# A change to a kernel

A Trainium2 kernel in Tile. Each change is traced through the code before it is run; then its result is given, and at the end why.

## The inputs

From the reference program:

~~~python
D_MODEL = 1024
BATCH = 1
SEQ = 1024
DEPTH = 1
DEC_BATCH = 1
DEC_SEQ = 32
PAST_LEN = 256
CHUNK = 64
HEAD_DIM = 64
H_MLSTM = 4
H_FOX = 8
G_GMLP = 4
D_MLSTM = H_MLSTM * HEAD_DIM
D_FOX = H_FOX * HEAD_DIM
D_GMLP = G_GMLP * HEAD_DIM
D_MIX = D_MLSTM + D_FOX + D_GMLP
MLP_CHUNK = 128
Q_BLOCK = 128
D_FF = ((8 * D_MODEL + 3 * 256 - 1) // (3 * 256)) * 256
IN_SIZES = (D_MLSTM, D_MLSTM, D_MLSTM, D_MLSTM, H_MLSTM, H_MLSTM, D_FOX, D_FOX, D_FOX, H_FOX, D_GMLP, D_GMLP)
N_IN = 4 * D_MLSTM + 2 * H_MLSTM + 3 * D_FOX + H_FOX + 2 * D_GMLP
ALPHA = (2 * DEPTH) ** 0.25
BETA = (8 * DEPTH) ** -0.25
LN_EPS = 1e-5
HN_EPS = 1e-6
FOX_SCALE = HEAD_DIM ** -0.5
kernel_name = "hybrid_mlstm_fox_gmlp_stream_step"
_drawn_inputs = setup_inputs
def setup_inputs(seed: int = 0) -> dict:
    key = jax.random.key(seed)
    ks = jax.random.split(key, 40)
    cnt = [0]
    def nk():
        cnt[0] += 1
        return ks[cnt[0] - 1]
    def nrm(shape, s=1.0):
        return s * jax.random.normal(nk(), shape, jnp.float32)
    def uni(shape, lo, hi):
        return jax.random.uniform(nk(), shape, jnp.float32, lo, hi)
    return {
        'x_prompt': nrm((BATCH, SEQ, D_MODEL)),
        'x_sample': nrm((DEC_BATCH, DEC_SEQ, D_MODEL)),
        'cache_fox_k': nrm((DEPTH, DEC_BATCH, PAST_LEN, H_FOX, HEAD_DIM)),
        'cache_fox_v': nrm((DEPTH, DEC_BATCH, PAST_LEN, H_FOX, HEAD_DIM)),
        'cache_fox_logf': jax.nn.log_sigmoid(3.5 + nrm((DEPTH, DEC_BATCH, PAST_LEN, H_FOX))),
        'state_mlstm_C': nrm((DEPTH, DEC_BATCH, H_MLSTM, HEAD_DIM, HEAD_DIM), 0.5),
        'state_mlstm_n': nrm((DEPTH, DEC_BATCH, H_MLSTM, HEAD_DIM), 0.5),
        'state_mlstm_m': nrm((DEPTH, DEC_BATCH, H_MLSTM)),
        'c_prompt': nrm((BATCH, D_MODEL)),
        'c_sample': nrm((DEC_BATCH, D_MODEL)),
        'w_ada': nrm((DEPTH, D_MODEL, 6 * D_MODEL), 0.5 * D_MODEL ** -0.5),
        'b_ada': nrm((DEPTH, 6 * D_MODEL), 0.05),
        'w_in': nrm((DEPTH, D_MODEL, N_IN), D_MODEL ** -0.5),
        'b_mlstm_i': nrm((DEPTH, H_MLSTM), 0.1),
        'b_mlstm_f': uni((DEPTH, H_MLSTM), 3.0, 6.0),
        'mlstm_norm_g': 1.0 + nrm((DEPTH, D_MLSTM), 0.05),
        'b_fox_f': uni((DEPTH, H_FOX), 2.0, 5.0),
        'gmlp_ln_g': 1.0 + nrm((DEPTH, D_GMLP), 0.05),
        'gmlp_ln_b': nrm((DEPTH, D_GMLP), 0.05),
        'gmlp_ws': nrm((DEPTH, G_GMLP, MLP_CHUNK, MLP_CHUNK), MLP_CHUNK ** -0.5),
        'gmlp_bs': 1.0 + nrm((DEPTH, G_GMLP, MLP_CHUNK), 0.1),
        'w_o': nrm((DEPTH, D_MIX, D_MODEL), BETA * D_MIX ** -0.5),
        'ln1_g': 1.0 + nrm((DEPTH, D_MODEL), 0.05),
        'ln1_b': nrm((DEPTH, D_MODEL), 0.05),
        'w_gate': nrm((DEPTH, D_MODEL, D_FF), D_MODEL ** -0.5),
        'w_up': nrm((DEPTH, D_MODEL, D_FF), D_MODEL ** -0.5),
        'w_down': nrm((DEPTH, D_FF, D_MODEL), BETA * D_FF ** -0.5),
        'ln2_g': 1.0 + nrm((DEPTH, D_MODEL), 0.05),
        'ln2_b': nrm((DEPTH, D_MODEL), 0.05),
    }
def setup_inputs(seed=0):
    import zlib
    import numpy as np
    out = dict(_drawn_inputs(seed))
    spreads = {}
    factors = {'cache_fox_logf': 31.829, 'mlstm_norm_g': 8.0, 'gmlp_bs': 3.118}
    for name, (base, spread) in spreads.items():
        noise = np.random.default_rng([zlib.crc32(name.encode()), seed]).standard_normal(out[name].shape)
        drawn = base * np.exp(spread * noise) if base else spread * noise
        out[name] = __import__('jax').numpy.asarray(drawn.astype(out[name].dtype))
    for name, factor in factors.items():
        out[name] = (out[name] * factor).astype(out[name].dtype)
    return out
~~~

## The kernel

This version passes the check below. Parts that the changes do not touch are left out, as marked.

~~~python
from contextlib import ExitStack
import concourse.bass as bass
import concourse.tile as tile
from concourse import mybir
from concourse.masks import make_causal_mask, make_identity, make_upper_triangular
F32 = mybir.dt.float32
F32R = mybir.dt.float32r
AF = mybir.ActivationFunctionType
ALU = mybir.AluOpType
AX = mybir.AxisListType
PSUM = bass.MemoryType.PSUM
DRAM = bass.MemoryType.DRAM
P = 128
D = 1024
KT = 8
S = 1024
T = 1056
NS = 32
PAST = 256
GO = (0, 512)
GN = (512, 544)
QD = 3
MM = (((0, 256), (256, 512)), ((0, 272), (272, 544)))
LN = MM
GROUPS = ((0, 3), (3, 3), (6, 4), (10, 4), (14, 4), (18, 4))
WOB = 5
RAW = 3
WB = 3
ALPHA = 2.0 ** 0.25
LN_EPS = 1e-5
HN_EPS = 1e-6
NEG = -1e30
def f(ap):
    return ap.bitcast(F32)
class Kernel:
    def __init__(self, ctx, tc, d):
        self.ctx, self.tc, self.nc, self.d = ctx, tc, tc.nc, d
        self.n = 0
        self.phase = "start"
    def pool(self, name, bufs=1, ctx=None, **kw):
        if "space" not in kw:
            kw["reuse_waits"] = "tile"
        return (ctx or self.ctx).enter_context(self.tc.tile_pool(name=name, bufs=bufs, **kw))
    def t(self, pool, shape, dt=F32, tag=None, bufs=None):
        self.n += 1
        kw = {} if bufs is None else {"bufs": bufs}
        return pool.tile(shape, dt, tag=tag, name=f"{self.phase}_{tag}_{self.n}", **kw)
    def load(self, out, in_):
        self.nc.sync.dma_start(out, in_)
    def store(self, out, in_):
        self.nc.sync.dma_start(out, in_)
    def weights(self, src, nk, ncol, eng=None):
        nc = self.nc
        out = []
        step = min(nk, 1056 // ncol)
        for k0 in range(0, nk, step):
            w = step * ncol
            raw = self.t(self.wp, [P, 1056], F32, "raw", RAW)
            self.load(raw[:, :w], src[:, k0 * ncol:k0 * ncol + w])
            hi = self.t(self.wp, [P, 1056], F32R, "whi", WB)
            lo = self.t(self.wp, [P, 1056], F32R, "wlo", WB)
            nc.scalar.copy(hi[:, :w], raw[:, :w])
            (eng or nc.vector).tensor_tensor(lo[:, :w], raw[:, :w], f(hi[:, :w]), ALU.subtract)
            for k in range(step):
                out.append((hi[:, k * ncol:(k + 1) * ncol], lo[:, k * ncol:(k + 1) * ncol]))
        return out
    def gemm(self, ps, w, cols, xh, xl, start=True, stop=True):
        nc = self.nc
        n = len(w)
        for k in range(n):
            hi, lo = w[k][0][:, cols], w[k][1][:, cols]
            nc.tensor.matmul(ps, hi, xh(k), start=start and k == 0, stop=False)
            nc.tensor.matmul(ps, hi, xl(k), start=False, stop=False)
            nc.tensor.matmul(ps, lo, xh(k), start=False, stop=stop and k == n - 1)
    def constants(self):
# ... lines 76 to 112 left out
        nc.scalar.activation(e, self.ct, AF.Exp, scale=-1.0)
# ... lines 114 to 119 left out
        self.sf = t([72, NS], "sf")
    def ada(self, u, pool, tag, bufs, ppool, ptag):
        self.phase = "ada"
        nc = self.nc
        ps = self.t(ppool, [P, 512], F32, ptag)
        for half in range(2):
            raw = self.t(pool, [P, 1056], F32, tag, bufs)[:, :1024]
            self.load(raw, self.d["w_ada"][u, :, half * 1024:(half + 1) * 1024])
            for k in range(4):
                nc.tensor.matmul(ps[32 * k:32 * k + 32, :256], self.c32[:, 4 * half + k, :],
                                 raw[:, k * 256:(k + 1) * 256], start=half == 0, stop=half == 1)
        a = self.t(self.pada, [P, 256], F32, "adas", 2)
        nc.scalar.copy(a, ps[:, :256])
        pt = ps[:, 256:512]
        for half in range(2):
            nc.tensor.transpose(pt[:, half * P:(half + 1) * P], a[:, half * P:(half + 1) * P], self.ident)
        m = self.t(self.pada, [P, 4], F32, "adam", 2)
        nc.vector.tensor_reduce(m.rearrange("p (h j) -> p h j", h=2), pt.rearrange(
            "p (h g j) -> p h j g", h=2, g=4)[:, :, 0:2, :], AX.X, ALU.add)
        self.ada_end(u, m)
    def ada_end(self, u, po):
        for half in range(2):
            self.nc.vector.tensor_scalar(self.mod[:, u, half, :], po[:, 2 * half:2 * half + 2],
                                         self.colp[:, 2 * u + half:2 * u + half + 1],
                                         1.0 if half == 1 or u >= 16 else 0.0, ALU.add, ALU.add)
        if u >= 16:
            self.nc.vector.tensor_scalar(self.mod[:, u], self.mod[:, u], 1.0 / ALPHA, None, ALU.mult)
    def ada_late(self, u):
        self.phase = "ada"
        nc = self.nc
        acc = self.t(self.pl, [P, 256], F32, "adac0", 2)
        acs = self.t(self.pl, [P, 512], F32, "adac1", 1)
        for half in range(2):
            raw = self.t(self.pl, [P, 1024], F32, "late", 2)
            self.load(raw, self.d["w_ada"][u, :, half * 1024:(half + 1) * 1024])
            for k in range(4):
                w, c = raw[:, k * 256:(k + 1) * 256], self.cs[:, 4 * half + k, 0:1]
                if half or k:
                    nc.vector.scalar_tensor_tensor(acc, w, c, acc, ALU.mult, ALU.add)
                else:
                    nc.vector.tensor_scalar(acc, w, c, None, ALU.mult)
            nc.gpsimd.tensor_tensor(raw.rearrange("p (k e) -> p k e", k=4), raw.rearrange("p (k e) -> p k e", k=4),
                                    self.cs[:, 4 * half:4 * half + 4, 1:2].to_broadcast([P, 4, 256]), ALU.mult)
            nc.gpsimd.tensor_tensor(acs if half == 0 else raw[:, :512], raw[:, :512], raw[:, 512:], ALU.add)
        nc.gpsimd.tensor_tensor(acs, acs, raw[:, :512], ALU.add)
        nc.gpsimd.tensor_tensor(acs[:, :256], acs[:, :256], acs[:, 256:], ALU.add)
        po = self.t(self.pt, [P, 512], F32, "t")
        for half in range(2):
            for i in range(2):
                nc.tensor.matmul(po[:, 2 * half + i:2 * half + i + 1],
                                 (acs if i else acc)[:, half * P:(half + 1) * P], self.one, start=True, stop=True)
        self.ada_end(u, po)
    def modcol(self, what, k):
        u, half = {"sh1": (k, 0), "sc1": (k, 1), "sh2": (8 + k, 0), "sc2": (8 + k, 1),
                   "g1": (16 + k // 2, k % 2), "g2": (20 + k // 2, k % 2)}[what]
        return [self.mod[:, u, half, j:j + 1] for j in range(2)]
    def parts(self, c, lo, hi):
        if c == 0 or hi <= 512:
            return ((lo, hi, 0),)
        return ((lo, 512, 0), (512, hi, 1)) if lo < 512 else ((lo, hi, 1),)
    def h1(self, k):
        nc = self.nc
# ... lines 182 to 187 left out
        for g in range(2):
            hi, lo = self.h1t[g]
            src = h[:, GO[g]:GO[g] + GN[g]]
            nc.scalar.copy(hi[:, k, :], src)
            nc.vector.tensor_tensor(lo[:, k, :], src, f(hi[:, k, :]), ALU.subtract)
        nc.scalar.copy(self.hs[:, k, 0:NS], h[:, S:])
        nc.vector.tensor_tensor(self.hs[:, k, NS:], h[:, S:], f(self.h1t[1][0][:, k, 512:]), ALU.subtract)
    def h1parts(self, o, n):
        g = o // 512
        o -= GO[g]
        return [lambda k, x=x: x[:, k, o:o + n] for x in self.h1t[g]]
    def ranges(self, groups):
        return [(GO[g] + a, b - a) for g in groups for a, b in MM[g]]
    def fm_unit(self, src, evac, groups=(0, 1)):
        self.phase = "fm"
        w = self.weights(src, KT, P)
        for o, n in self.ranges(groups):
            ps = self.t(self.pg, [P, 512], F32, "g")
            self.gemm(ps[:, :n], w, slice(0, P), *self.h1parts(o, n))
            evac(o, n, ps[:, :n])
    def fm_first(self, src, evac):
        self.phase = "fm"
        parts = [(m, o, n) for o, n in ((0, 512), (512, 272), (784, 272)) for m in range(2)]
        banks = [self.t(p, [P, 512], F32, x) for p, x in
                 ((self.pg, "g"), (self.pg, "g"), (self.pg, "g"), (self.pss, "s"), (self.pss, "s"), (self.po, "o"))]
        w = None
        self.ada(0, self.p0, "araw", 7, self.pt, "t")
        for k in range(KT):
            if k < KT - 1:
                self.ada(k + 1, self.p0, "araw", 7, self.pt, "t")
            self.h1(k)
            self.phase = "fm"
            if w is None:
                w = self.weights(src, KT, 256)
            for (m, o, n), ps in zip(parts, banks):
                h, l = self.h1parts(o, n)
                self.gemm(ps[:, :n], w[k:k + 1], slice(m * P, (m + 1) * P), lambda _: h(k), lambda _: l(k),
                          start=k == 0, stop=k == KT - 1)
        for (m, o, n), ps in zip(parts, banks):
            for x in range(0, n, 272):
                y = min(n, x + 272)
                evac[m](o + x, y - x, ps[:, x:y])
    def tm_unit(self, src, ncol, evac, tiles=range(9)):
        nc = self.nc
        self.phase = "tm"
        w = self.weights(src, KT, ncol)
        for tt in tiles:
            ps = self.t(self.pg, [P, 512], F32, "g")
            for k in range(KT):
                hi, lo = w[k]
                if tt < 8:
                    xh, xl = (x(k) for x in self.h1parts(tt * P, P))
                    nc.tensor.matmul(ps[:, :ncol], xh, hi, start=k == 0, stop=False)
                    nc.tensor.matmul(ps[:, :ncol], xh, lo, start=False, stop=False)
                    nc.tensor.matmul(ps[:, :ncol], xl, hi, start=False, stop=k == 7)
                else:
                    if k:
                        nc.tensor.matmul(ps[:32, :ncol], self.hs[:, k, 0:NS], lo, start=False, stop=False)
                    nc.tensor.matmul(ps[:64, :ncol], self.hs[:, k, :], hi, start=k == 0, stop=k == 7)
                    if k == 0:
                        nc.tensor.matmul(ps[:32, :ncol], self.hs[:, k, 0:NS], lo, start=False, stop=False)
            if tt < 8:
                evac(tt, ps, P)
            else:
                tmp = self.t(self.sm, [NS, 264], F32, "tmsum", 1)
                nc.scalar.copy(tmp[:, :ncol], ps[32:64, :ncol])
                r = self.t(self.sm, [NS, 264], F32, "tmres", 1)
                nc.vector.tensor_tensor(r[:, :ncol], ps[:32, :ncol], tmp[:, :ncol], ALU.add)
                evac(tt, r, NS) if evac != self.evac_gmlp else evac(tt, r, NS, ps)
    def evac_v(self, half):
        nc = self.nc
        def evac(tt, ps, n):
            nc.vector.tensor_copy(self.G[:n, tt, 8 * half:8 * half + 8], ps[:n, 256:264])
            cols = slice(256 * half, 256 * half + 256)
            if tt == 8:
                nc.vector.tensor_copy(self.vs[:, cols], ps[:n, :256])
                self.store(self.d["o_vs"][:, cols], self.vs[:, cols])
                return
            raw = self.t(self.sm, [P, 256], F32, "traw", 2)
            nc.scalar.copy(raw, ps[:, :256])
            self.store(self.d["o_v"][tt * P:(tt + 1) * P, cols], raw)
            hl = self.t(self.sm, [P, 4, 2, 64], F32R, "vhl", 2)
            src = ps[:, :256].rearrange("p (h e) -> p h e", h=4)
            nc.vector.tensor_copy(hl[:, :, 0, :], src)
            nc.vector.tensor_tensor(hl[:, :, 1, :], src, f(hl[:, :, 0, :]), ALU.subtract)
            self.store(self.dv[:, tt, 512 * half:512 * half + 512],
                       f(hl).rearrange("p h two e -> p (h two e)"))
        return evac
    def evac_raw(self, dst):
        nc = self.nc
        def evac(tt, ps, n):
            if tt < 8:
                raw = self.t(self.sm, [P, 256], F32, "traw", 2)
                nc.scalar.copy(raw, ps[:, :256])
                self.store(dst[:, tt, :], raw)
            else:
                self.store(dst[:n, tt, :], ps[:n, :256])
        return evac
    def rstd(self, out, var, eps, sp, tag, bufs=1):
        nc = self.nc
        nc.scalar.activation(out, var, AF.Ln, bias=eps)
        nc.scalar.activation(out, out, AF.Exp, scale=-0.5)
        v = self.t(sp, list(out.shape), F32, tag, bufs)
        nc.vector.scalar_tensor_tensor(v, var, eps, out, ALU.add, ALU.mult)
        nc.vector.tensor_tensor(v, v, out, ALU.mult)
        nc.vector.tensor_scalar(v, v, -0.5, 1.5, ALU.mult, ALU.add)
        nc.vector.tensor_tensor(out, out, v, ALU.mult)
    def evac_gv(self, tt, ps, n):
        nc = self.nc
        st = self.t(self.sm, [P, 6], F32, "bst", 2)
# ... lines 298 to 307 left out
        if tt == 8:
            self.store(self.d["o_vn"], v[:n])
    def evac_qk(self, h):
        nc = self.nc
        def evac(o, n, ps):
            hi = self.t(self.sm, [P, 272], F32R, "qkh", 3)
            lo = self.t(self.sm, [P, 272], F32R, "qkl", 2)
            kr = self.t(self.sm, [P, 272], F32, "qkr", 3)
            nc.scalar.activation(hi[:, :n], ps, AF.Copy, scale=self.qsc)
            nc.vector.scalar_tensor_tensor(lo[:, :n], ps, self.qsc, f(hi[:, :n]), ALU.mult, ALU.subtract)
            nc.gpsimd.tensor_tensor(kr[:, :n], f(hi[:, :n]), f(lo[:, :n]), ALU.add)
            self.store(self.dqh[h, :, o:o + n], f(hi[:, :n]))
            self.store(self.dql[h, :, o:o + n], f(lo[:, :n]))
            self.store(self.d["o_kT"][h, :, o:o + n], kr[64:, :n])
            if o + n == T:
                nc.gpsimd.tensor_copy(self.qks[:, h, :], kr[:, n - NS:n])
        return evac
    def evac_mqk(self, i, scale):
        nc = self.nc
        def evac(o, n, ps):
            r = self.t(self.sm, [P, 272], F32, "qkr", 3)
            nc.scalar.activation(r[:, :n], ps, AF.Copy, scale=scale)
            self.store(self.dmqk[:, i, o:o + n], r[:, :n])
        return evac
    def gates(self):
        self.phase = "gates"
# ... lines 334 to 392 left out
        src = rb[0:4]
# ... lines 394 to 400 left out
        A = src
        M = tmp[1] if A is tmp[0] else tmp[0]
        m0 = t([4, 10], "m0")
# ... lines 404 to 439 left out
        ctx.close()
    def mlstm_states(self):
        nc, d = self.nc, self.d
        self.C = self.t(self.cst, [P, 2, 130], F32, "C")
        self.Cs = self.t(self.cst, [P, 2, 130], F32, "Cs")
        for x in (self.C, self.Cs):
            nc.gpsimd.memset(x, 0.0)
        for i in range(2):
            r = slice(64 * i, 64 * i + 64)
            self.load(self.Cs[r, :, 65 * i:65 * i + 64], d["state_C"][r])
            self.load(self.Cs[r, :, 65 * i + 64:65 * i + 65], d["state_n"][r].unsqueeze(2))
        self.d0c = self.t(self.cst, [P, 2, 9], F32, "d0c")
        for i in range(2):
            src = self.dd0.rearrange("(a two) j -> two a j", two=2)[i]
            self.load(self.d0c[64 * i:64 * i + 64], src.partition_broadcast(64))
        nc.scalar.activation(self.d0c, self.d0c, AF.Exp)
    def mlstm(self, j):
        self.phase = "mlstm"
        nc, mx = self.nc, self.mx
        L = P if j < 8 else NS
        C = self.C if j < 8 else self.Cs
        o = j * P
        t = lambda shape, tag, bufs=1: self.t(mx, shape, F32, tag, bufs)
        qk = t([P, 4, P], "mqk", 1)
        self.load(qk[:, :, :L], self.dmqk[:, :, o:o + L])
        qb = t([P, 2, 2, P], "mqb")
        nc.gpsimd.memset(qb, 0.0)
        for a in range(2):
            r = slice(64 * a, 64 * a + 64)
            self.load(qb[r, :, a, :L], self.dmqk[r, 0:2, o:o + L])
        v = t([P, 4, 65], "mv1", 1)
        nc.gpsimd.memset(v[:, :, 64:65], 1.0)
        self.load(v[:L, :, 0:64], self.dmv[:L, j, :].rearrange("p (h e) -> p h e", h=4))
        mo = t([P, 256], "mo", 1)
        self.load(mo[:L], self.dmo[:L, j, :])
        mb = t([P, 4, P], "mb", 1)
        self.load(mb[:L, :, :L], self.dM[:, j, :L].partition_broadcast(L))
        col = self.col[:, j]
        nc.scalar.activation(mo[:L], mo[:L], AF.Exp, scale=-1.0)
        nc.scalar.activation(mo[:L], mo[:L], AF.Ln, bias=self.one[:L])
        nc.scalar.activation(mo[:L], mo[:L], AF.Exp, scale=-1.0)
        nc.gpsimd.tensor_tensor(mo[:L], mo[:L], self.rowp[:L, 16:272], ALU.mult)
        w = t([P, 4, P], "mw")
        for h in range(4):
            nc.vector.scalar_tensor_tensor(w[:L, h, :L], mb[:L, h, :L], col[:L, 0, h:h + 1],
                                           self.maskbig[:L, :L], ALU.subtract, ALU.max)
        nc.scalar.activation(w[:L, :, :L], w[:L, :, :L], AF.Exp, scale=-1.0)
        st = self.t(self.pss, [P, 512], F32, "s")
        for i in range(2):
            nc.tensor.matmul(st[:L, 256 * i:256 * i + 256].rearrange("p (a q) -> p a q", a=2)[:, :, :L],
                             qk[:, 2 + i, :L], qb[:, i, :, :L], start=True, stop=True)
        nc.vector.tensor_tensor(w[:L, :, :L], st[:L].rearrange("p (h q) -> p h q", h=4)[:, :, :L], w[:L, :, :L], ALU.mult)
        kt = self.t(self.pt, [P, 512], F32, "t")
        for i in range(2):
            nc.tensor.transpose(kt[:L, i * P:(i + 1) * P], qk[:, 2 + i, :L], self.ident)
        kw = t([P, 4, 64], "mkw")
        nc.vector.tensor_tensor(kw[:L], kt[:L, :256].rearrange("p (h e) -> p h e", h=4),
                                col[:L, 3, :].unsqueeze(2).to_broadcast([L, 4, 64]), ALU.mult)
        nd = self.t(self.pss, [P, 512], F32, "s")
        for h in range(4):
            nc.tensor.matmul(nd[:L, 65 * h:65 * h + 65], w[:L, h, :L], v[:L, h, :], start=True, stop=True)
        tot = t([P, 4, 65], "mtot")
        if j:
            qi = self.t(self.pss, [P, 512], F32, "s")
            for i in range(2):
                nc.tensor.matmul(qi[:L, 130 * i:130 * i + 130], qk[:, i, :L], C[:, i, :], start=True, stop=True)
            nc.vector.tensor_tensor(tot[:L], qi[:L, :260].rearrange("p (h e) -> p h e", h=4),
                                    col[:L, 1, :].unsqueeze(2).to_broadcast([L, 4, 65]), ALU.mult)
            nc.vector.tensor_tensor(tot[:L], nd[:L, :260].rearrange("p (h e) -> p h e", h=4), tot[:L], ALU.add)
        else:
            nc.vector.tensor_copy(tot[:L], nd[:L, :260].rearrange("p (h e) -> p h e", h=4))
        dc = self.t(self.pss, [P, 512], F32, "s")
        for i in range(2):
            nc.tensor.matmul(dc[:, 130 * i:130 * i + 130], kw[:L, 2 * i:2 * i + 2, :].rearrange("p h e -> p (h e)"),
                             v[:L, 2 * i:2 * i + 2, :].rearrange("p h e -> p (h e)"), start=True, stop=True)
        for i in range(2):
            for a in range(2):
                r, q = slice(64 * a, 64 * a + 64), slice(65 * a, 65 * a + 65)
                s = dc[r, 130 * i + 65 * a:130 * i + 65 * a + 65]
                if j:
                    nc.vector.scalar_tensor_tensor(C[r, i, q], C[r, i, q], self.d0c[r, i, j:j + 1], s, ALU.mult, ALU.add)
                else:
                    nc.vector.tensor_copy(C[r, i, q], s)
        if j >= 7:
            oc, on = ("o_C", "o_n") if j == 7 else ("o_Cs", "o_ns")
            for a in range(2):
                r = slice(64 * a, 64 * a + 64)
                self.store(self.d[oc][r], C[r, :, 65 * a:65 * a + 64])
                self.store(self.d[on][r].unsqueeze(2), C[r, :, 65 * a + 64:65 * a + 65])
        den = t([P, 4], "mden")
        nc.vector.scalar_tensor_tensor(den[:L], tot[:L, :, 64], -1.0, tot[:L, :, 64], ALU.mult, ALU.max)
        nc.vector.tensor_tensor(den[:L], den[:L], col[:L, 2, :], ALU.max)
        nc.vector.reciprocal(den[:L], den[:L])
        bc = lambda x: x[:L].unsqueeze(2).to_broadcast([L, 4, 64])
        hm = t([P, 4, 64], "mhm")
        nc.vector.tensor_tensor(hm[:L], tot[:L, :, 0:64], bc(den), ALU.mult)
        mu = t([P, 4], "mmu")
        nc.vector.tensor_reduce(mu[:L], hm[:L], AX.X, ALU.add)
        nc.vector.tensor_scalar(mu[:L], mu[:L], 1.0 / 64, None, ALU.mult)
        nc.vector.tensor_tensor(hm[:L], hm[:L], bc(mu), ALU.subtract)
        sq = t([P, 4, 64], "msq")
        nc.scalar.activation(sq[:L], hm[:L], AF.Square)
        var = t([P, 4], "mvar")
        nc.vector.tensor_reduce(var[:L], sq[:L], AX.X, ALU.add)
        nc.vector.tensor_scalar(var[:L], var[:L], 1.0 / 64, None, ALU.mult)
        rs = t([P, 4], "mrs")
        self.rstd(rs[:L], var[:L], self.eps6[:L], mx, "mrt")
        nc.vector.tensor_tensor(hm[:L], hm[:L], bc(rs), ALU.mult)
        nc.vector.tensor_tensor(hm[:L], hm[:L], mo[:L].rearrange("p (h e) -> p h e", h=4), ALU.mult)
        self.to_mix(hm.rearrange("p h e -> p (h e)"), j, L, 0, mx)
    def to_mix(self, x, j, L, k0, pool, bank=None):
        nc = self.nc
        ps = bank or self.t(self.pt, [P, 512], F32, "t")
        for i in range(2):
            nc.tensor.transpose(ps[:, i * P:i * P + L], x[:L, i * P:(i + 1) * P], self.ident[:L, :L])
        s = self.t(pool, [P, 2, P], F32, "mixs", 2)
        nc.scalar.copy(s[:, :, :L], ps[:, :256].rearrange("p (i q) -> p i q", i=2)[:, :, :L])
        c = min(j // 4, 1)
        o = j * P - GO[c]
        self.store(self.dmix[c][:, k0:k0 + 2, o:o + L], s[:, :, :L])
    def evac_gmlp(self, tt, ps, n, bank=None):
        nc = self.nc
        vn = self.t(self.sm, [P, 256], F32, "gvn", 2)
        self.load(vn[:n], self.dvn[:n, tt, :])
        u = self.t(self.sm, [P, 256], F32, "traw", 2)
        nc.scalar.copy(u[:n], ps[:n, :256])
        bank = bank or ps
        z = bank[:, 256:512]
        for g in range(4):
# ... lines 569 to 575 left out
    def fox(self, h, chunks):
        self.phase = "fox"
        mx = self.mx
        q0, q1 = chunks[0][0] * P, (chunks[-1][-1] + 1) * P
        nq, nk, nb = q1 - q0, q1, q1 // P
        t = lambda shape, dt, tag, bufs: self.t(mx, shape, dt, tag, bufs)
        b = self.foxbufs
        k1 = t([P, nk], F32R, "k1", b[0])
        qp = t([P, nq], F32R, "qp", b[1])
        k2 = t([68, nk], F32R, "k2", b[2])
        q2 = t([68, nq], F32R, "q2", b[1])
        v = t([P, nb, P], F32R, "v", b[3])
        qs = slice(q0, q1)
        self.load(f(qp[0:64]), self.dqh[h, 0:64, qs])
        self.load(f(qp[64:128]), self.dql[h, 0:64, qs])
        self.load(f(k1[0:64]), self.dqh[h, 64:128, :nk])
        self.load(f(k1[64:128]), self.dqh[h, 64:128, :nk])
        self.load(f(q2[0:64]), self.dqh[h, 0:64, qs])
        self.load(f(q2[64:68]), self.dfs[h, 2:6, qs])
        self.load(f(k2[0:64]), self.dql[h, 64:128, :nk])
        self.load(f(k2[64:68]), self.dfs[h, 0:4, :nk])
        self.load(f(v), self.dv[:, :nb, h * P:(h + 1) * P])
        for tiles in chunks:
            o = tiles[0] * P - q0
            n = len(tiles) * P
            self.fox_chunk(h, tiles, nk, n, k1, k2, qp[:, o:o + n], q2[:, o:o + n], v)
    def fox_chunk(self, h, tiles, W, nq, k1, k2, qp, q2, v):
        nc, mx = self.nc, self.mx
        nb = tiles[-1] + 1
        t = lambda shape, dt, tag, bufs: self.t(mx, shape, dt, tag, bufs)
        probs = []
        for i in tiles:
            n = (i + 1) * P
            qc = slice((i - tiles[0]) * P, (i - tiles[0] + 1) * P)
            half = n if n <= 512 else (n // 2 + 127) // 128 * 128
            cuts = [(0, half)] + ([(half, n)] if half < n else [])
            mxs = self.t(mx, [P, 2], F32, "fmx", 3)
            sums = self.t(mx, [P, 2], F32, "fsm", 3)
            pr = t([P, W], F32, "p", 4)
            banks = []
            for x, (lo, hi) in enumerate(cuts):
                s = self.t(self.pss, [P, 512], F32, "s")
                w = hi - lo
                nc.tensor.matmul(s[:, :w], qp[:, qc], k1[:, lo:hi], start=True, stop=False)
                nc.tensor.matmul(s[:, :w], q2[:, qc], k2[:, lo:hi], start=False, stop=True)
                if hi == n:
                    nc.vector.tensor_tensor(s[:, w - P:w], s[:, w - P:w], self.maskneg, ALU.add)
                nc.vector.tensor_reduce(mxs[:, x:x + 1], s[:, :w], AX.X, ALU.max, negate=True)
                banks.append(s)
            if len(cuts) > 1:
                nc.vector.tensor_tensor(mxs[:, 0:1], mxs[:, 0:1], mxs[:, 1:2], ALU.min)
            for x, (lo, hi) in enumerate(cuts):
                nc.scalar.activation(pr[:, lo:hi], banks[x][:, :hi - lo], AF.Exp, bias=mxs[:, 0:1],
                                     accum_out=sums[:, x:x + 1])
            if len(cuts) > 1:
                nc.vector.tensor_tensor(sums[:, 0:1], sums[:, 0:1], sums[:, 1:2], ALU.add)
            nc.vector.reciprocal(sums[:, 0:1], sums[:, 0:1])
            nc.vector.tensor_scalar(pr[:, :n], pr[:, :n], sums[:, 0:1], None, ALU.mult)
            probs.append(pr)
        o = self.t(self.po, [P, 512], F32, "o")
        full = tiles[0] + 1
        order = [0] + list(range(full, nb)) + list(range(1, full))
        held = None
        for x, b in enumerate(order):
            first = max(0, b - tiles[0])
            ps = self.t(self.pt, [P, 512], F32, "t")
            lo = first * P
            for y in range(first, len(tiles)):
                nc.tensor.transpose(ps[:, y * P:(y + 1) * P], probs[y][:, b * P:(b + 1) * P], self.ident)
            ph = t([P, max(nq, 384)], F32R, "pth", 3)
            pl = t([P, nq], F32R, "ptl", 2)
            nc.scalar.copy(ph[:, lo:nq], ps[:, lo:nq])
            nc.vector.tensor_tensor(pl[:, lo:nq], ps[:, lo:nq], f(ph[:, lo:nq]), ALU.subtract)
            nc.tensor.matmul(o[:, :nq] if b == 0 else o[0:64, lo:nq], v[:, b, :] if b == 0 else v[:, b, 0:64],
                             pl[:, lo:nq], start=b == 0, stop=False)
            if b == 0 and full == 1:
                held = ph
            else:
                nc.tensor.matmul(o[:, lo:nq], v[:, b, :], ph[:, lo:nq], start=False, stop=full > 1 and x == nb - 1)
        if held is not None:
            nc.tensor.matmul(o[:, :nq], v[:, 0, :], held[:, :nq], start=False, stop=True)
        tmp = t([64, nq], F32, "fo", 1)
        r = t([64, nq], F32, "fr", 1)
        nc.scalar.copy(tmp[:, :nq], o[64:128, :nq])
        nc.vector.tensor_tensor(r[:, :nq], o[0:64, :nq], tmp[:, :nq], ALU.add)
        c = tiles[0] // 4
        o = tiles[0] * P - GO[c]
        self.store(self.dmix[c][64 * (h % 2):64 * (h % 2) + 64, 2 + h // 2, o:o + nq], r[:, :nq])
    def fox_sample(self):
        self.phase = "foxs"
        nc, d = self.nc, self.d
        t = lambda shape, tag, bufs=1, dt=F32: self.t(self.mx, shape, dt, tag, bufs)
        N = PAST + NS
        lf = t([P, 2, 8], "lfc")
        self.load(lf, d["cache_lf"])
        lp = t([P, 2, 96], "q2", self.foxbufs[1])
        nc.gpsimd.memset(lp, 0.0)
        nc.vector.tensor_copy(lp[:, :, 64:72], lf)
        ps = self.t(self.pt, [P, 512], F32, "t")
# ... lines 675 to 677 left out
        F = fr[64:72, 0, :]
# ... lines 679 to 693 left out
        for g in range(2):
# ... lines 695 to 730 left out
            self.store(self.dmix[1][:, 2 + 2 * g:4 + 2 * g, 512:544], res)
    def ln_begin(self, eng):
        t = lambda tag: self.t(self.pn, [P, 544], F32, tag, 2)
        return {"zs": t("zs"), "qs": t("qs"), "pv": t("pv"), "eng": eng}
    def ln_pivot(self, st, z, sl):
        nc = self.nc
        ps = self.t(self.pt, [P, 512], F32, "t")
        n = sl.stop - sl.start
        nc.tensor.matmul(ps[:, :n], self.ones8, z[:, 0, sl], start=True, stop=True)
        nc.scalar.copy(st["pv"][:, sl], ps[:, :n])
        nc.vector.tensor_tensor(z[:, 0, sl], z[:, 0, sl], st["pv"][:, sl], ALU.subtract)
    def ln_sum(self, st, z, m, sl):
        nc = self.nc
        if m == 0:
            nc.scalar.activation(st["qs"][:, sl], z[:, 0, sl], AF.Square)
            return
        sq = self.t(self.p2, [P, 272], F32, "tmp", 4)[:, :sl.stop - sl.start]
        nc.scalar.activation(sq, z[:, m, sl], AF.Square)
        st["eng"].tensor_tensor(st["zs"][:, sl], z[:, 0, sl] if m == 1 else st["zs"][:, sl], z[:, m, sl], ALU.add)
        nc.vector.tensor_tensor(st["qs"][:, sl], st["qs"][:, sl], sq, ALU.add)
# ... lines 751 to 762 left out
        nc.scalar.activation(r, r, AF.Exp, scale=-0.5)
# ... lines 764 to 769 left out
    KORDER = (2, 3, 4, 5, 0, 1, 6, 7)
    def operand(self, c, pool):
        self.hh[c], self.hl[c] = ({a: self.t(pool, [P, KT, b - a], F32R, f"{x}{a}", 1) for a, b in MM[c]}
                                  for x in ("ah", "al"))
    def wo_mix(self, c, ks):
        self.phase = f"wo{c}"
        nc = self.nc
        for a, b in MM[c]:
            for k in ks:
                r = self.t(self.p2, [P, 272], F32, "tmp", 4)[:, :b - a]
                self.load(r, self.dmix[c][:, k, a:b])
                nc.scalar.copy(self.hh[c][a][:, k], r)
                nc.vector.tensor_tensor(self.hl[c][a][:, k], r, f(self.hh[c][a][:, k]), ALU.subtract)
    def wo_res(self, c, pool):
        z = self.z[c] = self.t(pool, [P, KT, GN[c]], F32, f"z{c}", 1)
        for k in range(KT):
            self.load(z[:, k], self.d["xT"][k, :, GO[c]:GO[c] + GN[c]])
    def wo(self, c, st, cuts, eng):
        self.phase = f"wo{c}"
        nc, z, hh, hl = self.nc, self.z[c], self.hh[c], self.hl[c]
# ... lines 790 to 803 left out
    def sublayer_end(self, c, z, m, ps, gate, st, a, b):
        sl = slice(a, b)
        if st and m:
            self.nc.gpsimd.tensor_tensor(z[:, m, sl], z[:, m, sl], st["pv"][:, sl], ALU.subtract)
        g = self.modcol(gate, m)
        for x, y, i in self.parts(c, a, b):
            self.nc.vector.scalar_tensor_tensor(z[:, m, x:y], ps[:, x - a:y - a], g[i], z[:, m, x:y],
                                                ALU.mult, ALU.add)
        if st:
            if m == 0:
                self.ln_pivot(st, z, sl)
            self.ln_sum(st, z, m, sl)
    def ln1(self, c, st, a, b):
        self.phase = f"lna{c}"
# ... lines 818 to 831 left out
    def ln_consts(self):
        nc = self.nc
        self.lng = self.t(self.cst, [P, KT, 2], F32, "lng")
        self.lnb = self.t(self.cst, [P, KT, 2], F32, "lnb")
        for i in range(2):
            nc.vector.tensor_tensor(self.lng[:, :, i], self.colp[:, 48:56], self.mod[:, 8:16, 1, i], ALU.mult)
            nc.vector.tensor_tensor(self.lnb[:, :, i], self.colp[:, 56:64], self.mod[:, 8:16, 1, i], ALU.mult)
            nc.vector.tensor_tensor(self.lnb[:, :, i], self.lnb[:, :, i], self.mod[:, 8:16, 0, i], ALU.add)
    def up(self, c, j, act, pool, cuts):
        self.phase = f"up{c}"
# ... lines 842 to 873 left out
    def down(self, c, g, act, cuts, st=None, kept=None):
        j0, nj = GROUPS[g]
        for m in range(KT):
# ... lines 877 to 879 left out
            elif m % 2 == 0:
                w = self.weights(self.d["w_dn"][m // 2][:, j0 * 256:(j0 + nj) * 256], nj, 256)
            for a, b in cuts:
                p = self.t((self.pg, self.pu)[m % 2], [P, 512], F32, self.utag[m % 2])
                self.gemm(p[:, :b - a], w, slice(m % 2 * P, m % 2 * P + P), lambda k: act[j0 + k][0][:, a:b],
                          lambda k: act[j0 + k][1][:, a:b])
                self.sublayer_end(c, self.z[c], m, p, "g2", st, a, b)
    def ln2(self, c, ranges, tail=False):
        self.phase = f"lnb{c}"
        nc, z = self.nc, self.z[c]
        stats = [self.ln_stats(st, slice(a, b)) for st, a, b in ranges]
        for (r, e), (_, a, b) in zip(stats, ranges):
            for k in range(KT):
                zk = z[:, k, a:b]
                nc.vector.tensor_tensor(zk, zk, r, ALU.mult)
                (nc.gpsimd if k % 3 == 1 else nc.vector).tensor_tensor(zk, zk, e, ALU.add)
                g, o = self.colp[:, 64 + k:65 + k], self.colp[:, 72 + k:73 + k]
                if tail and k % 3 == 2:
                    nc.vector.tensor_scalar(zk, zk, g, o, ALU.mult, ALU.add)
                else:
                    nc.scalar.activation(zk, zk, AF.Identity, bias=o, scale=g)
                self.store(self.d["o_yT"][k, :, GO[c] + a:GO[c] + b], zk)
    def mixers(self):
        for h in range(8):
            self.fox(h, ((4, 5), (6, 7)))
            if h in (1, 3, 5, 6, 7):
                self.mlstm(self.nextm)
                self.nextm += 1
        self.fox_sample()
    def run(self):
        nc, d = self.nc, self.d
        dr = self.pool("dr", space=DRAM)
        t = lambda shape, tag: self.t(dr, shape, F32, tag)
        self.dqh = t([8, P, T], "dqh")
        self.dql = t([8, P, T], "dql")
        self.dv = t([P, 8, 1024], "dv")
        self.dmqk = t([P, 4, T], "dmqk")
        self.dmv = t([P, 9, 256], "dmv")
        self.dmo = t([P, 9, 256], "dmo")
        self.dvn = t([P, 9, 256], "dvn")
        self.dfs = t([8, 6, S], "dfs")
        self.dsf = t([8, 2, PAST + NS], "dsf")
        self.dM = t([4, 9, P], "dM")
        self.dd0 = t([4, 9], "dd0")
        self.dmix = [t([P, KT, GN[c]], f"dmix{c}") for c in range(2)]
        self.pg = self.pool("pg", 3, space=PSUM)
        self.pt = self.pool("pt", 2, space=PSUM)
        s3 = ExitStack()
        self.pss = self.pool("pss", 2, ctx=s3, space=PSUM)
        self.po = self.pool("po", 1, ctx=s3, space=PSUM)
        self.wp = self.pool("wp")
# ... lines 931 to 941 left out
        self.col = self.t(self.cst, [P, 9, 4, 4], F32, "col")
        w2, w3 = d["w_in"], d["w_in_f"]
        s0 = ExitStack()
        self.p0 = self.pada = self.pool("p0", ctx=s0)
        self.c32 = self.t(self.cst, [P, KT, 32], F32, "c32")
        nc.vector.memset(self.c32, 0.0)
        nc.vector.tensor_copy(self.c32[:, :, 0:2], self.cs)
        self.fm_first(w2[0], [self.evac_mqk(i, 1.0) for i in range(2)])
        s0.close()
        self.load(self.rowp, d["rowp"])
        self.load(self.wsp, d["wsT"])
        for g in range(4):
            nc.gpsimd.tensor_tensor(self.wsp[:, g, :], self.wsp[:, g, :], self.tri, ALU.mult)
        sl = ExitStack()
        self.pl = self.pool("pl", ctx=sl)
        w1 = d["w_in_v"]
        rest = list(range(16, 20)) + list(range(8, 16))
        def more(n):
            for u in rest[:n]:
                self.ada_late(u)
            del rest[:n]
        def qk(h):
            self.fm_unit(w3[2 + h], self.evac_qk(h), (0, 1) if h < QD else (0,))
            self.fox(h, ((0, 1, 2, 3),))
            more(1)
        self.tm_unit(w1[0], 264, self.evac_v(0))
        more(1)
        self.tm_unit(w1[1], 264, self.evac_v(1))
        self.gates()
        more(1)
        s2 = ExitStack()
        self.mx = self.pool("mx0", ctx=s2)
        self.foxbufs = (2, 1, 1, 2)
        qk(0)
        qk(1)
        for i in range(2):
            self.fm_unit(w3[i], self.evac_mqk(2 + i, 0.125))
        self.mlstm_states()
        qk(2)
        self.tm_unit(w2[1], 256, self.evac_raw(self.dmv))
        qk(3)
        self.tm_unit(w2[2], 256, self.evac_raw(self.dmo))
        for h in range(4, 8):
            qk(h)
            self.mlstm(h - 4)
        more(16)
        self.nextm = 4
        s2.close()
        sl.close()
        self.ph = self.pool("ph")
        self.pz = self.pool("pz")
        self.p2 = self.pada = self.pool("p2")
        self.hh, self.hl, self.z = {}, {}, {}
        self.wo_res(0, self.pz)
        self.operand(0, self.ph)
        self.wo_mix(0, self.KORDER[:6])
        for tiles in (range(4), range(4, 9)):
            self.tm_unit(w2[3], 256, self.evac_gv, tiles)
            self.tm_unit(w2[4], 256, self.evac_gmlp, tiles)
        s6.close()
        self.wo_mix(0, self.KORDER[6:])
        self.pn = self.pool("pn")
        self.ln_consts()
        st = self.ln_begin(nc.gpsimd)
        for cut in MM[0]:
            self.wo(0, st, (cut,), nc.vector)
        self.operand(0, self.ph)
        for a, b in MM[0]:
            self.ln1(0, st, a, b)
        for h in range(QD, 8):
            self.fm_unit(w3[2 + h], self.evac_qk(h), (1,))
        s1.close()
        s4 = ExitStack()
# ... lines 1015 to 1018 left out
        pa = self.pool("pa0", ctx=s5)
        self.pu, self.utag = self.pg, "gg"
        act = {}
        last = len(GROUPS) - 1
# ... lines 1023 to 1060 left out
def build(tc, d):
    with ExitStack() as ctx:
        Kernel(ctx, tc, d).run()
_OUTS = {
# ... lines 1065 to 1068 left out
def _layout(inputs):
# ... lines 1070 to 1072 left out
    def units(w, ncol):
        K, N = w.shape
        return w.reshape(K // 128, 128, N // ncol, ncol).transpose(2, 1, 0, 3).reshape(N // ncol, 128, -1)
# ... lines 1076 to 1095 left out
    mq, mk, mv, mo, mi, mf, fq, fk, fv, ff, gu, gv = np.split(
        w, np.cumsum([256, 256, 256, 256, 4, 4, 512, 512, 512, 8, 256]).tolist(), axis=1)
    a["w_in_v"] = np.concatenate([units(np.concatenate([fv[:, :256], mi, mf], axis=1), 264),
                                  units(np.concatenate([fv[:, 256:], ff], axis=1), 264)], axis=0)
    qk = np.stack([fq.reshape(1024, 8, 64), fk.reshape(1024, 8, 64)], axis=2).reshape(1024, 1024)
# ... lines 1101 to 1114 left out
def _collect(r):
    import numpy as np
    y = r["o_yT"].reshape(1024, 1056).T
    k = r["o_kT"].transpose(2, 0, 1)
    v = r["o_v"].reshape(1, 1, 1024, 8, 64)
    def state(C, n, m):
        return (C.transpose(1, 0, 2).reshape(1, 1, 4, 64, 64), n.T.reshape(1, 1, 4, 64), m.reshape(1, 1, 4))
    out = (y[None, :1024], y[None, 1024:], k[None, None, :1024], v, r["o_lf"].reshape(1, 1, 1024, 8),
           *state(r["o_C"], r["o_n"], r["o_m"]),
           k[None, None, 1024:], r["o_vs"].reshape(1, 1, 32, 8, 64), r["o_lfs"].reshape(1, 1, 32, 8),
           *state(r["o_Cs"], r["o_ns"], r["o_ms"]), r["o_vn"].reshape(1, 1, 32, 256))
    return tuple(np.ascontiguousarray(z) for z in out)
def program(arrays):
    import concourse.bacc as bacc
    nc = bacc.Bacc("TRN2", target_bir_lowering=False, num_devices=1)
    d = {k: nc.dram_tensor(k, v.shape, mybir.dt.from_np(v.dtype), kind="ExternalInput").ap()
         for k, v in arrays.items()}
    for k, s in _OUTS.items():
        d[k] = nc.dram_tensor(k, s, F32, kind="ExternalOutput").ap()
    with tile.TileContext(nc, schedule_with_timeline_sim=True) as tc:
        build(tc, d)
    return nc
def kernel(**inputs):
    from concourse.bass_utils import run_bass_kernel_spmd
    arrays = _layout(inputs)
    nc = program(arrays)
    r = run_bass_kernel_spmd(nc, [arrays], core_ids=[0])
    return _collect(r.results[0])
~~~

## The check

Each version is built for the chip and then run in the instruction-level simulator with its race detector on. The run must end, and the outputs must be finite and agree with the reference within bounds. A version can fail by a data race, a semaphore race, a deadlock, NaN or inf, wrong values, a read of memory that it has not written, or a refusal by the build. The simulator fills memory that was never written with NaN and refuses most reads of bytes that still belong to an earlier tile. Tile gives a tile its slot at its first write; tiles of one tag take their slots in the order in which the code first writes them, while other ready work may be reordered; a deadlock over slots is found when the kernel is built.

## Change 1, to the kernel above

~~~diff
--- before.py
+++ after.py
@@ -19,17 +19,27 @@
 PAST = 256
 GO = (0, 512)
 GN = (512, 544)
-QD = 3
+QD = 2
 MM = (((0, 256), (256, 512)), ((0, 272), (272, 544)))
 LN = MM
 GROUPS = ((0, 3), (3, 3), (6, 4), (10, 4), (14, 4), (18, 4))
 WOB = 5
+ORDER = "q0 f0 a q1 f1 a q2 f2 a k0 k1 s q3 f3 a v q4 f4 a q5 f5 a o q6 f6+m0 a q7 f7+m1 a m2+m3"
+ADAPOS = 3
+GENG = (0, 0, 0, 0)
+FP = (0, 0)
 RAW = 3
 WB = 3
 ALPHA = 2.0 ** 0.25
 LN_EPS = 1e-5
 HN_EPS = 1e-6
 NEG = -1e30
+def weave(*parts):
+    parts = list(parts)
+    while parts:
+        for p in list(parts):
+            if next(p, parts) is parts:
+                parts.remove(p)
 def f(ap):
     return ap.bitcast(F32)
 class Kernel:
@@ -144,13 +154,20 @@
                                          1.0 if half == 1 or u >= 16 else 0.0, ALU.add, ALU.add)
         if u >= 16:
             self.nc.vector.tensor_scalar(self.mod[:, u], self.mod[:, u], 1.0 / ALPHA, None, ALU.mult)
-    def ada_late(self, u):
+    def ada_late(self, u, alt=False):
         self.phase = "ada"
         nc = self.nc
-        acc = self.t(self.pl, [P, 256], F32, "adac0", 2)
-        acs = self.t(self.pl, [P, 512], F32, "adac1", 1)
+        if alt:
+            acc = self.t(self.pada, [P, 256], F32, "adas", 2)
+        else:
+            acc = self.t(self.pl, [P, 256], F32, "adac0", 2)
+            acs = self.t(self.pl, [P, 512], F32, "adac1", 1)
         for half in range(2):
-            raw = self.t(self.pl, [P, 1024], F32, "late", 2)
+            if alt:
+                raw = self.t(self.wp, [P, 1056], F32, "raw", RAW)[:, :1024]
+                acs = acs if half else raw[:, :512]
+            else:
+                raw = self.t(self.pl, [P, 1024], F32, "late", 2)
             self.load(raw, self.d["w_ada"][u, :, half * 1024:(half + 1) * 1024])
             for k in range(4):
                 w, c = raw[:, k * 256:(k + 1) * 256], self.cs[:, 4 * half + k, 0:1]
@@ -227,10 +244,10 @@
             for x in range(0, n, 272):
                 y = min(n, x + 272)
                 evac[m](o + x, y - x, ps[:, x:y])
-    def tm_unit(self, src, ncol, evac, tiles=range(9)):
+    def tm_unit(self, src, ncol, evac, tiles=range(9), eng=None):
         nc = self.nc
         self.phase = "tm"
-        w = self.weights(src, KT, ncol)
+        w = self.weights(src, KT, ncol, eng)
         for tt in tiles:
             ps = self.t(self.pg, [P, 512], F32, "g")
             for k in range(KT):
@@ -479,6 +496,8 @@
         nc.scalar.activation(mo[:L], mo[:L], AF.Ln, bias=self.one[:L])
         nc.scalar.activation(mo[:L], mo[:L], AF.Exp, scale=-1.0)
         nc.gpsimd.tensor_tensor(mo[:L], mo[:L], self.rowp[:L, 16:272], ALU.mult)
+        yield
+        self.phase = "mlstm"
         w = t([P, 4, P], "mw")
         for h in range(4):
             nc.vector.scalar_tensor_tensor(w[:L, h, :L], mb[:L, h, :L], col[:L, 0, h:h + 1],
@@ -489,12 +508,16 @@
             nc.tensor.matmul(st[:L, 256 * i:256 * i + 256].rearrange("p (a q) -> p a q", a=2)[:, :, :L],
                              qk[:, 2 + i, :L], qb[:, i, :, :L], start=True, stop=True)
         nc.vector.tensor_tensor(w[:L, :, :L], st[:L].rearrange("p (h q) -> p h q", h=4)[:, :, :L], w[:L, :, :L], ALU.mult)
+        yield
+        self.phase = "mlstm"
         kt = self.t(self.pt, [P, 512], F32, "t")
         for i in range(2):
             nc.tensor.transpose(kt[:L, i * P:(i + 1) * P], qk[:, 2 + i, :L], self.ident)
         kw = t([P, 4, 64], "mkw")
         nc.vector.tensor_tensor(kw[:L], kt[:L, :256].rearrange("p (h e) -> p h e", h=4),
                                 col[:L, 3, :].unsqueeze(2).to_broadcast([L, 4, 64]), ALU.mult)
+        yield
+        self.phase = "mlstm"
         nd = self.t(self.pss, [P, 512], F32, "s")
         for h in range(4):
             nc.tensor.matmul(nd[:L, 65 * h:65 * h + 65], w[:L, h, :L], v[:L, h, :], start=True, stop=True)
@@ -508,6 +531,8 @@
             nc.vector.tensor_tensor(tot[:L], nd[:L, :260].rearrange("p (h e) -> p h e", h=4), tot[:L], ALU.add)
         else:
             nc.vector.tensor_copy(tot[:L], nd[:L, :260].rearrange("p (h e) -> p h e", h=4))
+        yield
+        self.phase = "mlstm"
         dc = self.t(self.pss, [P, 512], F32, "s")
         for i in range(2):
             nc.tensor.matmul(dc[:, 130 * i:130 * i + 130], kw[:L, 2 * i:2 * i + 2, :].rearrange("p h e -> p (h e)"),
@@ -526,6 +551,8 @@
                 r = slice(64 * a, 64 * a + 64)
                 self.store(self.d[oc][r], C[r, :, 65 * a:65 * a + 64])
                 self.store(self.d[on][r].unsqueeze(2), C[r, :, 65 * a + 64:65 * a + 65])
+        yield
+        self.phase = "mlstm"
         den = t([P, 4], "mden")
         nc.vector.scalar_tensor_tensor(den[:L], tot[:L, :, 64], -1.0, tot[:L, :, 64], ALU.mult, ALU.max)
         nc.vector.tensor_tensor(den[:L], den[:L], col[:L, 2, :], ALU.max)
@@ -546,6 +573,8 @@
         self.rstd(rs[:L], var[:L], self.eps6[:L], mx, "mrt")
         nc.vector.tensor_tensor(hm[:L], hm[:L], bc(rs), ALU.mult)
         nc.vector.tensor_tensor(hm[:L], hm[:L], mo[:L].rearrange("p (h e) -> p h e", h=4), ALU.mult)
+        yield
+        self.phase = "mlstm"
         self.to_mix(hm.rearrange("p h e -> p (h e)"), j, L, 0, mx)
     def to_mix(self, x, j, L, k0, pool, bank=None):
         nc = self.nc
@@ -598,7 +627,7 @@
         for tiles in chunks:
             o = tiles[0] * P - q0
             n = len(tiles) * P
-            self.fox_chunk(h, tiles, nk, n, k1, k2, qp[:, o:o + n], q2[:, o:o + n], v)
+            yield from self.fox_chunk(h, tiles, nk, n, k1, k2, qp[:, o:o + n], q2[:, o:o + n], v)
     def fox_chunk(self, h, tiles, W, nq, k1, k2, qp, q2, v):
         nc, mx = self.nc, self.mx
         nb = tiles[-1] + 1
@@ -630,8 +659,13 @@
             if len(cuts) > 1:
                 nc.vector.tensor_tensor(sums[:, 0:1], sums[:, 0:1], sums[:, 1:2], ALU.add)
             nc.vector.reciprocal(sums[:, 0:1], sums[:, 0:1])
-            nc.vector.tensor_scalar(pr[:, :n], pr[:, :n], sums[:, 0:1], None, ALU.mult)
+            if FP[tiles[0] // 4]:
+                nc.scalar.activation(pr[:, :n], pr[:, :n], AF.Copy, scale=sums[:, 0:1])
+            else:
+                nc.vector.tensor_scalar(pr[:, :n], pr[:, :n], sums[:, 0:1], None, ALU.mult)
             probs.append(pr)
+            yield
+            self.phase = "fox"
         o = self.t(self.po, [P, 512], F32, "o")
         full = tiles[0] + 1
         order = [0] + list(range(full, nb)) + list(range(1, full))
@@ -652,6 +686,8 @@
                 held = ph
             else:
                 nc.tensor.matmul(o[:, lo:nq], v[:, b, :], ph[:, lo:nq], start=False, stop=full > 1 and x == nb - 1)
+            yield
+            self.phase = "fox"
         if held is not None:
             nc.tensor.matmul(o[:, :nq], v[:, 0, :], held[:, :nq], start=False, stop=True)
         tmp = t([64, nq], F32, "fo", 1)
@@ -901,9 +937,9 @@
                 self.store(self.d["o_yT"][k, :, GO[c] + a:GO[c] + b], zk)
     def mixers(self):
         for h in range(8):
-            self.fox(h, ((4, 5), (6, 7)))
+            weave(self.fox(h, ((4, 5), (6, 7))))
             if h in (1, 3, 5, 6, 7):
-                self.mlstm(self.nextm)
+                weave(self.mlstm(self.nextm))
                 self.nextm += 1
         self.fox_sample()
     def run(self):
@@ -960,10 +996,6 @@
             for u in rest[:n]:
                 self.ada_late(u)
             del rest[:n]
-        def qk(h):
-            self.fm_unit(w3[2 + h], self.evac_qk(h), (0, 1) if h < QD else (0,))
-            self.fox(h, ((0, 1, 2, 3),))
-            more(1)
         self.tm_unit(w1[0], 264, self.evac_v(0))
         more(1)
         self.tm_unit(w1[1], 264, self.evac_v(1))
@@ -972,19 +1004,25 @@
         s2 = ExitStack()
         self.mx = self.pool("mx0", ctx=s2)
         self.foxbufs = (2, 1, 1, 2)
-        qk(0)
-        qk(1)
-        for i in range(2):
-            self.fm_unit(w3[i], self.evac_mqk(2 + i, 0.125))
-        self.mlstm_states()
-        qk(2)
-        self.tm_unit(w2[1], 256, self.evac_raw(self.dmv))
-        qk(3)
-        self.tm_unit(w2[2], 256, self.evac_raw(self.dmo))
-        for h in range(4, 8):
-            qk(h)
-            self.mlstm(h - 4)
-        more(16)
+        def emit(x):
+            i = int(x[1:] or 0)
+            if x[0] == "f":
+                return self.fox(i, ((0, 1, 2, 3),))
+            if x[0] == "m":
+                return self.mlstm(i)
+            if x[0] == "q":
+                self.fm_unit(w3[2 + i], self.evac_qk(i), (0, 1) if i < QD else (0,))
+            elif x[0] == "k":
+                self.fm_unit(w3[i], self.evac_mqk(2 + i, 0.125))
+            elif x[0] == "s":
+                self.mlstm_states()
+            elif x[0] == "a":
+                more(1)
+            else:
+                self.tm_unit(w2["-vo".index(x)], 256, self.evac_raw((None, self.dmv, self.dmo)["-vo".index(x)]))
+            return ()
+        for x in ORDER.split():
+            weave(*[iter(emit(y)) for y in x.split("+")])
         self.nextm = 4
         s2.close()
         sl.close()
@@ -995,9 +1033,16 @@
         self.wo_res(0, self.pz)
         self.operand(0, self.ph)
         self.wo_mix(0, self.KORDER[:6])
-        for tiles in (range(4), range(4, 9)):
-            self.tm_unit(w2[3], 256, self.evac_gv, tiles)
-            self.tm_unit(w2[4], 256, self.evac_gmlp, tiles)
+        def tail_ada():
+            for u in rest:
+                self.ada(u, self.wp, "raw", RAW, self.pg, "g")
+        for i in range(4):
+            if i == ADAPOS:
+                tail_ada()
+            self.tm_unit(w2[3 + i % 2], 256, (self.evac_gv, self.evac_gmlp)[i % 2], range(4 * (i // 2), 4 + i // 2 * 5),
+                         nc.gpsimd if GENG[i] else nc.vector)
+        if ADAPOS == 4:
+            tail_ada()
         s6.close()
         self.wo_mix(0, self.KORDER[6:])
         self.pn = self.pool("pn")
~~~

### Trace

1. Hunks in order.
 - Constants: `QD` 3→2, `ORDER`, `ADAPOS = 3`, `GENG` and `FP` all zero, and a round-robin `weave`.
 - `ada_late`: optional `alt` path on `pada` "adas" and `wp` "raw".
 - `tm_unit`: passes `eng` to `weights`.
 - `mlstm`: six `yield`s, so it becomes a generator. Its tags include "mqk", "mqb", "mv1", "mo", "mb", "mw", PSUM "s" and "t".
 - `fox` and `fox_chunk`: generators, with a ScalarE scaling branch under `FP`.
 - `mixers`: calls wrapped in `weave`.
 - `run`: the `qk` closure is replaced by `emit` over `ORDER`, and `more(16)` goes. `tail_ada` uses `wp` "raw" and `pg` "g". The gmlp loop is indexed by `i`.

2. `QD = 2`. Does head 2 lose its group 1? `emit` uses `(0, 1) if i < QD else (0,)`, and the late loop `for h in range(QD, 8)` runs `fm_unit(..., (1,))`, so head 2 gets columns 512 to 1055 there. The first pass reads only tiles 0..3, that is columns 0..511. Closed by the range.

3. `weave`. `next(p, parts) is parts` uses the list itself as the exhaustion mark; generators yield None, so only exhausted ones are removed. Copying with `list(parts)` makes removal safe. `iter(())` from a non-generator token ends at once. Sound.

4. `alt` in `ada_late`. The printed caller `self.ada_late(u)` leaves `alt=False`, where the tiles are the former ones. Nothing printed sets it true.

5. `eng`. `GENG[i]` is 0, so `nc.vector` is passed, and `(eng or nc.vector)` gives the same engine. `FP[...]` is 0 for both indices, so the `tensor_scalar` stays.

6. Token decoding. "v" has `x[1:]` empty, so `int(0)`. `"-vo".index` gives 1 for "v" (`w2[1]`, `dmv`) and 2 for "o" (`w2[2]`, `dmo`). "k0" and "k1" map to `evac_mqk(2)` and `evac_mqk(3)`. "s" precedes every m, and "v" and "o" precede q6, so `dmv`, `dmo`, `dmqk` and `C` are written in code order before m0 (for `C`, m1) reads them.

7. Ada count. `rest` holds 4 + 8 = 12 units. Two `more(1)` calls stand before `ORDER`, and `ORDER` has eight "a" tokens, making ten; 14 and 15 remain. Are they written before use? `tail_ada` runs at `i == 3`, and `ln_consts`, which reads `mod[:, 8:16]`, comes after. Units 16 to 19, for g1, are done earlier.

8. `tail_ada` operands. `self.pada` is `p2` by then; `c32` lies in `cst`. `raw` is [P, 1056], the same shape as `weights` uses under that tag. The matmuls write four 32-row quadrants of one bank, each with its own start at half 0; the Trainium skill's PSUM page makes groups in different quadrants of a bank independent. The transposes into columns 256..511 come after the copy of `ps[:, :256]`. No fault.

9. gmlp loop. `range(4 * (i // 2), 4 + i // 2 * 5)` is 0..3 for i = 0, 1 and 4..8 for i = 2, 3; weights alternate 3, 4. Same as the removed loop.

10. First woven pair, "f6+m0". Do shared PSUM tags lock? For chunk (0,1,2,3) each fox tile has `n <= 512`, so one cut and one "s" bank, evacuated before its yield. m0 takes "s" for st, nd and dc (j = 0 skips qi), each evacuated inside its own section. The "t" banks likewise. "o" belongs to fox alone; `held` occupies one of three "pth" slots and three more arrive through two slots. Fox tiles never wait on data of m0 nor m0 on fox. "f7+m1" is alike, with qi and nd both live in the two "s" slots, released by VectorE within that section. No cycle seen here.

11. Last token, "m2+m3": two copies of one generator share every single-buffered tag. Does a cycle arise? Code order by round:
 - Round 1: m2 writes `qk = t([P, 4, P], "mqk", 1)`, qb, v, mo, mb. Then m3 asks for the same tags.
 - Round 2: m2 writes mw and `st` ("s"); then m3 writes mw and `st` ("s").
 - Round 3: m2 writes kt and kw; then m3.
 - Round 4: m2 writes `nd` ("s") and `qi` ("s"); then m3.

12. The slot of "mqk". With one buffer, the first write of m3's qk, `self.load(qk[:, :, :L], self.dmqk[...])`, waits until m2's qk is released. Its last reader, as j = 2 is nonzero, is in round 4: `nc.tensor.matmul(qi[:L, 130 * i:130 * i + 130], qk[:, i, :L], C[:, i, :], ...)`. So m3.qk waits for m2.qi.

13. The order of "s". First writes follow code order: m2.st, m3.st, m2.nd, m2.qi. So m2.nd and m2.qi must come after the first write of m3.st. That write is `nc.tensor.matmul(st[:L, ...], qk[:, 2 + i, :L], qb[:, i, :, :L], ...)`, which reads m3's qk and therefore needs it loaded.

14. Could reordering escape? Other ready work may be pulled ahead, so m2's transposes and kw proceed despite the blocked load. But m2.qi cannot overtake m3.st within tag "s". The chain is m3.st → m3.qk loaded → m2.qk released → m2.qi done → m3.st already written. Two "s" slots do not help: it is the first-write order that binds, and even a free slot belongs to m3.st first. This closes a cycle on every schedule.

15. Side check for another buffer count: `self.t` passes `bufs` to `pool.tile`, and "mqk" is given 1 in unchanged code; `mx0` is opened with the default of one. The "mlstm" lines involved are all printed. "mo" and "mv1" repeat the pattern: v is read by m2.dc in round 5, and m3.nd, ordered before m2.dc in "s", needs m3.v. That is a second cycle of the same kind.

16. Left-out lines of `gates`, `fox_sample`, `ln1`, `evac_gv` and `evac_gmlp` do not bear on this.

17. Weighing: index, order and ada changes hold up. The interleaving of m2 and m3 over single-buffered "mqk" with the shared "s" tag makes a circular wait, independent of timing and met while the build allocates slots. Forecast: the build finds a deadlock over slots.

Verdict before the run: it deadlocks (chance of passing: 4 in 100).

### Result

The version deadlocked.

~~~text
DeadlockException: Deadlock detected!
Tile mlstm_mqk_794_4208 (needed by I-4209, InstDMACopy from kernel.py::59) is waiting for a slot of tag 'mqk' of pool 'mx0' (bufs=1); all of that tag's slots are held by mlstm_mqk_789_4191.
Tile mlstm_mw_801_4235 (needed by I-4236, InstTensorScalarPtr from kernel.py::503) is waiting for a slot of tag 'mw' of pool 'mx0' (bufs=1); all of that tag's slots are held by mlstm_mw_799_4225.
Tile mlstm_mv1_796_4214 (needed by I-4215, InstMemset from kernel.py::488) is waiting for a slot of tag 'mv1' of pool 'mx0' (bufs=1); all of that tag's slots are held by mlstm_mv1_791_4197.
Tile mlstm_mo_797_4217 (needed by I-4218, InstDMACopy from kernel.py::59) is waiting for a slot of tag 'mo' of pool 'mx0' (bufs=1); all of that tag's slots are held by mlstm_mo_792_4200.
Tile wo0_whi_1003_5408 (needed by I-5410, InstTensorCopy from kernel.py::72) is waiting for a slot of tag 'whi' of pool 'wp' (bufs=3); all of that tag's slots are held by wo0_whi_988_5297, wo0_whi_993_5334, wo0_whi_998_5371.
Tile wo0_raw_1017_5517 (needed by I-5518, InstDMACopy from kernel.py::59) is waiting for a slot of tag 'raw' of pool 'wp' (bufs=3); all of that tag's slots are held by wo0_raw_1002_5406, wo0_raw_1007_5443, wo0_raw_1012_5480.
If the tiles on a line above must be live at the same time, raise bufs= for their tag or give some of them another tag.
  line 1185, in kernel: nc = program(arrays)
  line 1179, in program: with tile.TileContext(nc, schedule_with_timeline_sim=True) as tc:
~~~

## Trying a fix

Steps 12 to 14 found it: `mlstm_mqk_794_4208` is m3's qk, held off by m2's `mlstm_mqk_789_4191` because of the token "m2+m3". More buffers would not do: woven, m3's qi reads `C` before m2's update in the next section.

~~~diff
--- before.py
+++ after.py
@@ -25,5 +25,5 @@
 GROUPS = ((0, 3), (3, 3), (6, 4), (10, 4), (14, 4), (18, 4))
 WOB = 5
-ORDER = "q0 f0 a q1 f1 a q2 f2 a k0 k1 s q3 f3 a v q4 f4 a q5 f5 a o q6 f6+m0 a q7 f7+m1 a m2+m3"
+ORDER = "q0 f0 a q1 f1 a q2 f2 a k0 k1 s q3 f3 a v q4 f4 a q5 f5 a o q6 f6+m0 a q7 f7+m1 a m2 m3"
 ADAPOS = 3
 GENG = (0, 0, 0, 0)
~~~

With m2 ended before m3 starts, every "s" tile of m2 precedes m3's first, so "mqk" and "mv1" are released without waiting on m3, and `C` passes from chunk 2 to chunk 3. No tile or space is added. The pairs of fox and mlstm stay woven. The `wo0` lines of the message are likely waits behind the cycle. The remaining risk is a second fault in `tail_ada` or in left-out lines; it weighs little. Chance of passing: 88 in 100.

The patched version passed the check.

The patched version passed, which confirms that taking m2 and m3 out of lockstep clears the deadlock and the check found no second failure in `tail_ada` or the left-out lines; it was not run on a chip. The wrong read of `C` rests on the code alone, as no run reached it. The patch cures the fault and gives up the weaving of m2 with m3; "f6+m0" and "f7+m1" stay woven and built without a deadlock.

## Why change 1 failed

The rule that decides is stated with the check: tiles of one tag are first written in the order of the code. A copy's slot release therefore must not stand behind a write that needs the tile waiting for that slot. The original kernel had the same single buffers, but called `self.mlstm(h - 4)` as a plain function, so each chunk was emitted to its end before the next began.

On a chip. The build stops while the instructions are being ordered, so no program exists and nothing reaches a chip.

The trace in hindsight. Steps 11 to 14 decided it. Step 15 is false in one part: "`mo` and `mv1` repeat the pattern". `mv1` does. `mo` does not: m3's `mo` is needed by m3's product with `hm` in round 6, and nothing of m2 waits for that; its line in the message is only a consequence. Step 10's clearance of `f6+m0` and `f7+m1` stands, as the patched version keeps both pairs and passed. The ada count in step 7 recounts correctly: 2 + 8 of 12, leaving 14 and 15. Step 17's "index, order and ada changes hold up" is too broad: the trace missed that `m2+m3` also breaks the recurrence through `C`. m3's `qi` in round 4 is emitted before m2 updates `C` in round 5, so m3 would have read the state as m1 left it.

To carry over. When two copies of one routine are interleaved over single-buffered tags, list each shared tag's first writes in the new code order, and check that no copy's slot release stands behind a write that needs, directly or through further waits, the other copy's tile from that same slot. Then check any state that one copy updates and the other reads: more buffers would not restore that order.
